# A change to a kernel

A Trainium2 kernel in raw Bass. Each change is traced through the code before it is run; then its result is given, and at the end why.

## The inputs

From the reference program:

~~~python
D_MODEL = 1024
BATCH = 1
SEQ = 512
DEPTH = 2
CHUNK = 64
N_A_LAYERS = DEPTH // 2
N_B_LAYERS = DEPTH - N_A_LAYERS
A_HEADS = 8
A_KEY_DIM = 128
A_VAL_DIM = D_MODEL // A_HEADS
A_FORGET_DIM = A_HEADS * A_KEY_DIM
A_IN_DIM = 2 * A_FORGET_DIM + 2 * D_MODEL
B_HEADS = 16
B_HEAD_DIM = D_MODEL // B_HEADS
B_DIM = B_HEADS * B_HEAD_DIM
B_PAST_CHUNKS = 8
B_BAND = (B_PAST_CHUNKS + 1) * CHUNK
REL_CLIP = 256
N_REL = REL_CLIP + CHUNK
FFN_DIM = -(-8 * D_MODEL // (3 * 256)) * 256
NORM_EPS = 1e-6
N_MOD = 6
MASK_VALUE = -1e30
MIN_FORGET = 1e-30
DEPTH_2 = 1
D_INNER = D_MODEL
M_WIDTH = D_INNER // 2
M_HEADS = 4
M_HEAD_DIM = M_WIDTH // M_HEADS
H_WIDTH = D_INNER - M_WIDTH
H_GROUPS = 8
HYENA_ORDER = 2
N_DIR = 2
CHUNK_2 = 128
FILTER_EMB = 33
FILTER_HIDDEN = 64
N_SIN = 3
DECAY_TARGET = 1e-2
FAST_DECAY_PCT = 0.3
SLOW_DECAY_PCT = 1.5
D_FF = 4 * D_MODEL
N_GATE = 2 * N_DIR * M_HEADS
EPS = 1e-6
OFF_MQ = 0
OFF_MK = OFF_MQ + M_WIDTH
OFF_HV = OFF_MK + M_WIDTH
def setup_inputs(seed=0):
    out = dict(first_inputs(seed))
    for name, value in second_inputs(seed + 1).items():
        if name != "x":
            out[name + "_2"] = value
    return out
def setup_inputs(seed=0):
    import zlib
    import numpy as np
    out = dict(_drawn_inputs(seed))
    spreads = {}
    factors = {'norm_mix': 6.774,
     'norm_ffn': 4.657,
     'a_out_norm': 7.838,
     'kv_norm': 8.0,
     'b_rel_bias': 2.927}
    for name, (base, spread) in spreads.items():
        noise = np.random.default_rng([zlib.crc32(name.encode()), seed]).standard_normal(out[name].shape)
        drawn = base * np.exp(spread * noise) if base else spread * noise
        out[name] = __import__('jax').numpy.asarray(drawn.astype(out[name].dtype))
    for name, factor in factors.items():
        out[name] = (out[name] * factor).astype(out[name].dtype)
    return out
~~~

## The kernel

This version passes the check below. Parts that the changes do not touch are left out, as marked.

~~~python
import math
from contextlib import ExitStack
import concourse.bass as bass
from concourse import mybir
F32 = mybir.dt.float32
F32R = mybir.dt.float32r
I8 = mybir.dt.int8
ALU = mybir.AluOpType
ACT = mybir.ActivationFunctionType
AX = mybir.AxisListType
P = 128
SEQ = 512
D = 1024
KC = D // P
TB = SEQ // P
SLOT = 2048
A_HEADS = 8
B_HEADS = 16
HD = D // B_HEADS
REL_CLIP = 256
CHUNK = 64
FFN = 2816
M_HEADS = 4
# ... lines 24 to 30 left out
MASK_VALUE = -1e30
# ... lines 32 to 44 left out
FFN_CH = FFN // P
MLP_CH = D_FF // P
FFN_G = FFN_CH // 2
# ... lines 48 to 53 left out
    def w(label, n, mods=0):
# ... lines 55 to 57 left out
    def one(label, i, mods=0):
# ... lines 59 to 63 left out
    for idx, (label, i) in enumerate(A_SLOTS):
# ... lines 65 to 99 left out
PAIR_STEPS = 10
HEAD_START = [16, 35, 46, 58, 70, 90, 101, 114, 125]
def plan_heads():
    at = {}
    for h in range(A_HEADS):
        first, gap = HEAD_START[h], HEAD_START[h + 1] - HEAD_START[h]
# ... lines 106 to 130 left out
SCALES = {SC1_0: (0, "norm_mix0"), SC2_0: (1, "norm_ffn0"), KSC: (2, "kv_norm"), SC1_1: (3, "norm_mix1"), SC2_1: (4, "norm_ffn1")}
MODS_MIX0, MODS_FFN0, MODS_OUT0, MODS_KV, MODS_ALL = range(5)
MOD_POINTS = [(M_DIRECT, 2), (M_POOLED, 5), (24, 6), (52, 13), (NM, NVMOD)]
assert sum(b <= W_AT[("fo0", 0)] - 1 for b in M_BEFORE) == 24
# ... lines 135 to 148 stand in the diff
                used[W_AT[slots[(i + 1) // (n // len(slots)) - 1]]] = events[0]
    def part(slot):
        events[0] += 1
        used[W_AT[slot]] = events[0]
    out("filt", 3, "dve")
    for o in (0, 1):
        out(f"taps{o}", 2 * TB, "dve")
        out(f"spec{o}", 4, "act", slots=[("spec", 2 * o)])
        out(f"spec{o}", 5, "act", slots=[("spec", 2 * o + 1)])
    for label, i in A_SLOTS:
# ... lines 159 to 173 left out
            if g:
                out(f"fo{layer}_{g - 1}", 8, "dve", 1, [(f"fo{layer}", g - 1)])
    ffn("0")
    out("kk", 8, "act", slots=[("kk", i) for i in range(4)])
# ... lines 178 to 185 stand in the diff
    part(("mv", 0))
    out("mv", 4, "act", slots=[("mv", 1)])
    out("mo", 4, "act", slots=[("mo", 0), ("mo", 1)])
    out("h2", 12, "dve", slots=[("h2", i) for i in range(6)])
    for o in (0, 1):
        for f in range(4):
            out(f"fa{o}_{f}", 1, "act", slots=[("dft", 4 * o)] if f == 3 else ())
            out(f"fb{o}_{f}", 1, "dve", slots=[("dft", 4 * o + 1)] if f == 3 else ())
        part(("dft", 4 * o + 2))
        out(f"iy{o}", 4, "dve", slots=[("dft", 4 * o + 3)])
    out("wo2", 8, "dve", slots=[("wo2", i) for i in range(4)])
    for g in range(MLP_G + 1):
        if g < MLP_G:
# ... lines 199 to 218 stand in the diff
def build(nc, A, stop=None):
    hi_ring, raw_ring = 2, 3
    ctx = ExitStack()
    with ctx:
# ... lines 223 to 226 left out
        bank = [ctx.enter_context(nc.psum_tensor(f"bank{i}", [P, SEQ], F32)) for i in range(8)]
# ... lines 228 to 230 left out
        u_hi = sb("u_hi", [P, KC, SEQ], F32R)
        u_lo = sb("u_lo", [P, KC, SEQ], F32R)
        g_hi = sb("g_hi", [P, NG, SEQ], F32R)
        g_lo = sb("g_lo", [P, NG, SEQ], F32R)
# ... lines 235 to 237 left out
        macc = sb("macc", [P, MRING, 256])
# ... lines 239 to 242 left out
        ident = sb("ident", [P, P])
# ... lines 244 to 247 left out
        scr = sb("scr", [P, 8, SEQ])
# ... lines 249 to 263 left out
        def view(ap, *dims):
            letters = "abcd"[:len(dims)]
            return ap.rearrange(f"p ({' '.join(letters)}) -> p {' '.join(letters)}", **dict(zip(letters, dims)))
        ar = Arena()
# ... lines 268 to 280 left out
        ar = Arena()
# ... lines 282 to 290 left out
        zf = scr[:, 2, :]
        ar = Arena()
        ff_s = view(ar(2 * SEQ), 2, SEQ)
        ff_h = view(ar(2 * SEQ), 2, SEQ)
        Facc = view(ar(KC * SEQ), KC, SEQ)
        ar = Arena()
        b_k = view(ar(KC * SEQ), KC, SEQ)
        b_q = view(ar(KC * SEQ), KC, SEQ)
# ... lines 299 to 310 stand in the diff
        m_v = view(ar(TB * HW), TB, HW)
        m_og = view(ar(M_HEADS * SEQ), M_HEADS, SEQ)
        m_w = view(ar(4 * 1280), 4, 1280)
        m_tri = view(ar(2 * P), 2, P)
        m_sel = view(ar(M_HEADS * P), M_HEADS, P)
        cv = view(ar(2 * SEQ), 2, SEQ)
# ... lines 317 to 328 left out
        ar = Arena(M_HEADS * SEQ)
# ... lines 330 to 342 left out
        product = sem("product")
        free = {"act": sem("out_free_act"), "dve": sem("out_free_dve")}
# ... lines 345 to 348 left out
        rel_in = [rel_in0, rel_in1]
        rel_ready, mask_ready, taps_in = sem("rel_ready"), sem("mask_ready"), sem("taps_in")
# ... lines 351 to 354 left out
        u_t, u_h, u_l = sem("u_t"), sem("u_h"), sem("u_l")
        g_h, g_l = sem("g_h"), sem("g_l")
# ... lines 357 to 362 left out
        at_s, at_sc, at_mx, at_e, at_p, at_tr, at_pt, at_o = (
            sem(x) for x in ("at_s", "at_sc", "at_mx", "at_e", "at_p", "at_tr", "at_pt", "at_o"))
# ... lines 365 to 385 left out
        def free_of(n):
            who, value = FREES[n]
            return free[who], value
        def used(label, i):
            return USED[W_AT[(label, i)]]
# ... lines 391 to 398 left out
        def finished(name, c):
            first = {"ffn0": "wo0", "kv": f"fo0_{FFN_G - 1}", "ffn1": "wo1", "final": f"fo1_{FFN_G - 1}", "post2": "wo2",
                     "mlp_post2": f"mout{MLP_G - 1}"}
            if name == "mix0":
                return x_in, 16
# ... lines 404 to 409 stand in the diff
            return ap.rearrange("p (n two m) -> p n two m", two=2, m=m)[:, :, 1, :]
        @block.sync
        def _(sp):
            sp.dma_start(vec[:, :], A["vec"]).then_inc(vec_in, 16)
            sp.dma_start(f_w1[0:FE, :], A["filt_w1"]).then_inc(filt_in, 16)
            sp.dma_start(f_z[0:FE, :], A["filt_z"]).then_inc(filt_in, 16)
            sp.dma_start(f_w2[0:FH, :, :], A["filt_w23"]).then_inc(filt_in, 16)
            where = []
            w = m = 0
            for s, item in enumerate(STREAM):
# ... lines 420 to 427 left out
                if item[0] == "W":
                    src = A["wts"][W_SOURCE[w]]
                    where.append(("W", w))
                    w += 1
                else:
                    src = A["wts"][M_SOURCE + m]
                    where.append(("M", m))
                    m += 1
                sp.dma_start(raw[s % raw_ring][:, :], src).then_inc(raw_in[s % raw_ring], 16)
            sp.wait_ge(h_upd, 24)
            sp.dma_start(A["out"].rearrange("(c p) t -> p c t", p=P), H[:, :, :]).then_inc(out_done, 16)
            sp.wait_ge(out_done, 16)
        @block.gpsimd
        def _(pl):
# ... lines 442 to 446 left out
            def sum_mods():
                pl.wait_ge(u_l, U_FFN0 + KC)
                for m in range(M_POOLED, NM):
                    s = M_STREAM[m]
                    src = raw[s % raw_ring]
# ... lines 452 to 458 left out
                    pl.tensor_tensor(macc[:, m % MRING, :], src[:, 0:256], src[:, 256:512], ALU.add).then_inc(m_pooled, 1)
# ... lines 460 to 463 left out
            pl.dma_start(f_w4[0:FH, :], A["filt_w4"]).then_inc(taps_in, 16)
            pl.dma_start(win, A["window"]).then_inc(taps_in, 16)
            pl.dma_start(f_bias[0:1, :], A["filt_bias"]).then_inc(taps_in, 16)
            pl.dma_start(ident[:, :], A["ident"]).then_inc(taps_in, 16)
            pl.dma_start(masks, A["masks"]).then_inc(mask_in, 16)
            pl.wait_ge(mask_in, 16)
            pl.tensor_copy(a_mask, masks.rearrange("p (l t) -> p l t", l=NLEV)).then_inc(mask_ready, 1)
            sum_mods()
            pl.wait_ge(*finished("kv", KC - 1))
# ... lines 473 to 479 stand in the diff
                    pl.wait_ge(rel_in[g % 2], 16 * (g // 2 + 1))
                    pl.memset(b_T[0:CHUNK, g % 2, SEQ - CHUNK:SEQ], MASK_VALUE).then_inc(rel_ready, 1)
            pl.wait_ge(*finished("final", KC - 1))
            pl.dma_start(m_tri, A["tri"]).then_inc(m_in, 16)
            pl.dma_start(m_sel[0:M_HEADS, :, :], A["sel"]).then_inc(m_in, 16)
            pl.wait_ge(m_in, 32)
            def mask_of(h):
                for d in range(2):
                    pl.wait_ge(ml_w, 2 * h + d + 1)
                    for i in range(TB):
                        c = m_off[d][i] + (0 if d == 0 else i * P)
                        w = m_w[:, 2 * (h % 2) + d, c:c + P]
                        last = pl.tensor_tensor(w, w, m_tri[:, d, :], ALU.mult)
                    last.then_inc(ml_m, 1)
# ... lines 494 to 522 left out
        def _(pe):
            events = [0]
            def three(out, lh, ll, rh, rl, start, stop):
                pe.matmul(out, lh, rh, start=start, stop=False, skip_group_check=True)
                pe.matmul(out, lh, rl, start=False, stop=False, skip_group_check=True)
                return pe.matmul(out, ll, rh, start=False, stop=stop, skip_group_check=True)
            def complete(mm, n=None, slot=None):
                mm.then_inc(product, 1)
                events[0] += 1
# ... lines 532 to 540 stand in the diff
                return w, w_hi[w % hi_ring], w_lo[w % hi_ring]
            def mods(w):
                for m in range(M_DIRECT, NM):
                    if M_BEFORE[m] == w:
                        pe.wait_ge(*summed(m))
# ... lines 546 to 552 left out
            def direct_mod(m):
                s = M_STREAM[m]
                src = raw[s % raw_ring]
# ... lines 556 to 563 left out
            def wait_u(count):
                pe.wait_ge(u_l, count)
            def slot_std(label, i, first, count, nout=2, hook=None):
                w, hi, lo = weights(label, i)
                banks = [claim(first + j) for j in range(nout)]
                for k in range(KC):
                    wait_u(count + k + 1)
                    for j in range(nout):
                        c = k * 256 + j * P
                        mm = three(banks[j][:, :], hi[:, c:c + P], lo[:, c:c + P], u_hi[:, k, :], u_lo[:, k, :],
                                   k == 0, k == KC - 1)
                        if k == KC - 1:
                            complete(mm, first + j, w if j == nout - 1 else None)
                    if hook:
                        hook(k)
                mods(w)
            def slot_tok(label, i, first, count, hook=None):
                w, hi, lo = weights(label, i)
                for kk in range(4):
                    k = 4 * (i % 2) + kk
                    wait_u(count + k + 1)
# ... lines 585 to 591 stand in the diff
                        elif kk == 3 and j == 3:
                            complete(mm, slot=w)
                        if hook and j % 2:
                            hook(2 * kk + j // 2)
                mods(w)
            def slot_four(label, i, first, hi_src, lo_src, ready, start=True, stop=True):
                w, hi, lo = weights(label, i)
                if start:
                    for j in range(4):
                        claim(first + j)
                for k in range(4):
# ... lines 603 to 609 stand in the diff
                        elif k == 3 and j == 3:
                            complete(mm, slot=w)
                mods(w)
            def slot_out(label, g, first, gcount):
                w, hi, lo = weights(label, g)
                for j in range(8):
                    b = claim(first + j)
                    for k in range(2):
                        pe.wait_ge(g_l, gcount + 2 * g + k + 1)
# ... lines 619 to 650 left out
            for o in (0, 1):
# ... lines 652 to 661 left out
                first = FIRST[f"spec{o}"]
# ... lines 663 to 669 left out
                w, hi, lo = weights("spec", 2 * o + 1)
# ... lines 671 to 681 left out
            def gram_bank(j):
                if j >= 2:
                    who, value = gram_free(j - 2)
# ... lines 685 to 710 left out
            def head_out(h):
# ... lines 712 to 719 left out
                for t in range(TB):
                    pe.matmul(b[:, t * P:(t + 1) * P], v[:, t, :], a_p[:, h % 2, t, :], start=(t == 0), stop=False,
                              skip_group_check=True)
# ... lines 723 to 725 left out
                for t in (0, 1):
                    mm = pe.matmul(b[:, 256:512], v[:, t, :], a_off[:, 256 + t * 256:512 + t * 256], start=False, stop=(t == 1),
                                   skip_group_check=True)
# ... lines 729 to 755 left out
            def ffn(layer, ucount, gcount):
                for g in range(FFN_G + 1):
                    if g < FFN_G:
                        for i in (2 * g, 2 * g + 1):
                            slot_std(f"fi{layer}", i, FIRST[f"fi{layer}_{i}"], ucount)
                    if g:
                        slot_out(f"fo{layer}", g - 1, FIRST[f"fo{layer}_{g - 1}"], gcount)
            norm("ffn0")
            ffn("0", U_FFN0, G_FFN0)
            norm("kv")
            for i in range(4):
# ... lines 767 to 814 stand in the diff
            norm("pre2")
            slot_std("mgate", 0, FIRST["mgate"], U_PRE2, nout=1)
            for i in range(4):
                slot_std("mqk", i, FIRST["mqk"] + 2 * i, U_PRE2)
                if i == 1:
                    pe.wait_ge(mg_rows, 1)
                    for what in range(2):
                        for d in range(2):
                            for j in range(TB):
                                c = (what * 8 + d * TB + j) * M_HEADS
                                rows = (gs if what == 0 else gt)[0:M_HEADS, d, j * P:(j + 1) * P]
# ... lines 826 to 833 left out
            pe.wait_ge(free["act"], FREES[FIRST["mv"] + 3][1])
            pe.wait_ge(cv_q, 8)
            pe.wait_ge(free["act"], FREES[FIRST["mo"] + 3][1])
# ... lines 837 to 897 left out
            for c in (10, 11):
                pe.wait_ge(*free_of(FIRST["h2"] + c))
# ... lines 900 to 903 left out
            for o in (0, 1):
                (wa, hi_a, lo_a), (wb, hi_b, lo_b) = weights("dft", 4 * o), weights("dft", 4 * o + 1)
                for f in range(4):
                    for name, w, hi, lo in (("fa", wa, hi_a, lo_a), ("fb", wb, hi_b, lo_b)):
                        n = FIRST[f"{name}{o}_{f}"]
                        b = claim(n)
                        for k in range(4):
                            pe.wait_ge(g_l, G_Z[o] + k + 1)
# ... lines 912 to 936 left out
        def _(act):
            fed = [0]
            def feed(upto):
                while fed[0] <= min(upto, NW - 1):
# ... lines 941 to 943 left out
                    if w >= hi_ring:
                        act.wait_ge(product, USED[w - hi_ring])
                    act.activation(w_hi[w % hi_ring][:, :], raw[s % raw_ring][:, :], ACT.Copy).then_inc(hi_done, 1)
                    fed[0] += 1
            def ahead(label, i):
# ... lines 949 to 955 stand in the diff
                for c in chunks:
                    act.wait_ge(*finished(name, c))
                    if 8 * MAIN[name] + c >= 2:
                        act.wait_ge(sq_add, 8 * MAIN[name] + c - 1)
                    act.activation(sq[c % 2], src[:, c, :], ACT.Square).then_inc(sq_done, 1)
            def root(n):
                act.wait_ge(n_col, n + 1)
                scale = 1.0 / P if 1 <= n <= A_HEADS else 1.0 / D
                act.activation(rt[:, 0:TB], bank[6][:, 0:TB], ACT.Sqrt, bias=zcol[:, 1:2], scale=scale).then_inc(n_root, 1)
            def upper_u(name, count, shift, reuse, between=None):
                fp = FROM_NORM[name]
                for c in range(KC):
                    act.wait_ge(u_t, fp + c + 1)
                    act.wait_ge(product, reuse(c))
                    act.activation(u_hi[:, c, :], tn[c % 4], ACT.Identity, bias=shift(c)).then_inc(u_h, 1)
# ... lines 971 to 981 left out
            act.activation(lbt[:, 1, :], lbt[:, 0, :], ACT.Exp).then_inc(lb_e, 1)
            act.dma_start(H[:, :, :], A["x"].rearrange("(c p) t -> p c t", p=P)).then_inc(x_in, 16)
# ... lines 984 to 987 left out
            for o in (0, 1):
                for t in range(TB):
                    for x in (0, 1):
                        act.wait_ge(tap_done, 8 * o + 2 * t + x + 1)
                        src = tap[:, 2 * x + t % 2, :]
                        if o:
                            act.wait_ge(product, used("spec", 1))
                        if o == x:
                            act.activation(g_hi[:, t, :], src, ACT.Copy).then_inc(g_h, 1)
                        else:
                            act.activation(u_hi[:, t + 4 * o, :], src, ACT.Copy).then_inc(u_h, 1)
# ... lines 999 to 1003 left out
                first = FIRST[f"spec{o}"]
                def spectrum(f):
# ... lines 1006 to 1014 left out
                    else:
# ... lines 1016 to 1018 left out
                        src, scale = (b[0:1, :], 1.0 / (2 * SEQ)) if f == 0 else (spec_ny[0:1, :], 1.0)
# ... lines 1020 to 1038 left out
            def do(events):
                for kind, h, step in events:
                    if kind == "columns":
                        root(1 + h)
                    if kind == "out":
                        step = PAIR_STEPS
# ... lines 1045 to 1085 left out
            def split_y(heads):
                for h in heads:
                    act.wait_ge(a_gated, h + 1)
                    act.wait_ge(product, used("g0", 3))
                    act.activation(u_hi[:, h, :], a_y[:, h, :], ACT.Copy).then_inc(u_h, 1)
# ... lines 1091 to 1094 left out
            def ffn(layer, ucount, gcount, sg):
                ahead_done = 0
                for g in range(FFN_G + 1):
                    if g < FFN_G:
                        for i in (2 * g, 2 * g + 1):
                            n = FIRST[f"fi{layer}_{i}"]
                            ahead(f"fi{layer}", i)
                            if i >= 2:
                                act.wait_ge(*free_of(FIRST[f"fi{layer}_{i - 2}"] + 1))
                            act.activation(ff_s[:, i % 2, :], read(n)[:, :], ACT.Silu).then_inc(sg_done, 1)
                            act.wait_ge(*free_of(n + 1))
                            if g >= 2:
                                act.wait_ge(product, used(f"fo{layer}", g - 2))
                            act.activation(g_hi[:, (gcount + i) % NG, :], ff_h[:, i % 2, :], ACT.Copy).then_inc(g_h, 1)
# ... lines 1109 to 1115 left out
            modulated("kv", U_KV, KSC, KSH, lambda c: used("fi0", FFN_CH - 1))
            for i in range(4):
                ahead("kk", i)
                for j in (0, 1):
                    evacuate(FIRST["kk"] + 2 * i + j, b_k[:, 2 * i + j, :])
            for i in range(4):
                ahead("vv", i)
                if i % 2:
# ... lines 1124 to 1155 stand in the diff
            root(NORM["ffn1"])
            modulated("ffn1", U_FFN1, SC2_1, SH2_1, lambda c: used("wo1", 3))
            ffn("1", U_FFN1, G_FFN1, FFN_CH)
            squares("final", H)
            root(NORM["final"])
            squares("pre2", H)
            root(NORM["pre2"])
            plain("pre2", U_PRE2, "pre2", lambda c: used("fi1", FFN_CH - 1))
# ... lines 1164 to 1166 left out
            def query_key(c):
                act.wait_ge(*free_of(FIRST["mqk"] + c))
# ... lines 1169 to 1172 left out
            act.activation(gt[0:M_HEADS], gt[0:M_HEADS], ACT.Exp, scale=-1.0).then_inc(mg_e, 1)
            act.wait_ge(mg_e, 1)
            act.activation(gt[0:M_HEADS], gt[0:M_HEADS], ACT.Ln, bias=onec[0:M_HEADS, 0:1]).then_inc(mg_l, 1)
            for i in range(4):
# ... lines 1177 to 1183 left out
                if i == 2:
                    act.wait_ge(mg_tr, 1)
                    act.wait_ge(mg_cc, 1)
                    act.activation(m_em, bank[7][:, 32:64], ACT.Exp, scale=-1.0).then_inc(mg_cc, 1)
# ... lines 1188 to 1195 left out
            def weights_of(h):
                for d in range(2):
                    act.wait_ge(ml_a, 2 * h + d + 1)
                    w = m_w[:, 2 * (h % 2) + d, :]
                    act.activation(w, w, ACT.Exp, scale=-1.0).then_inc(ml_w, 1)
# ... lines 1201 to 1281 left out
            for g in range(MLP_G + 1):
                if g < MLP_G:
                    ahead("mi", g)
                    for i in (2 * g, 2 * g + 1):
                        n = FIRST[f"mi{g}"] + i % 2
                        if i >= 2:
                            act.wait_ge(*free_of(FIRST[f"mi{g - 1}"] + i % 2))
# ... lines 1289 to 1291 left out
                if g < MLP_G:
                    for i in (2 * g, 2 * g + 1):
                        n = FIRST[f"mi{g}"] + i % 2
                        act.wait_ge(*free_of(n))
                        if g >= 2:
                            act.wait_ge(product, used("mout", g - 2))
                        act.activation(g_hi[:, (G_MLP + i) % NG, :], ff_h[:, i % 2, :], ACT.Copy).then_inc(g_h, 1)
# ... lines 1299 to 1301 left out
        def _(dve):
# ... lines 1303 to 1308 left out
            def take_mods(point):
                sums, vectors = MOD_POINTS[point]
                dve.wait_ge(mod_sum, sums)
                for e in range(MOD_POINTS[point - 1][1] if point else 0, vectors):
                    b0 = VEC["mod_b0"][0] + e * KC
                    dve.tensor_tensor(modc[:, e * KC:(e + 1) * KC], bank[7][:, e * KC:(e + 1) * KC], vec[:, b0:b0 + KC],
                                      ALU.add).then_inc(mod_col, 1)
                    if e in SCALES:
                        idx, gain = SCALES[e]
                        dve.wait_ge(mod_col, e + 1)
                        dve.scalar_tensor_tensor(acol[:, idx * KC:(idx + 1) * KC], modc[:, e * KC:(e + 1) * KC], 1.0, vcols(gain),
                                                 ALU.add, ALU.mult).then_inc(acol_done, 1)
# ... lines 1321 to 1325 left out
                    dve.tensor_tensor(w_lo[w % hi_ring][:, :], raw[W_STREAM[w] % raw_ring][:, :], w_hi[w % hi_ring][:, :].bitcast(F32),
                                      ALU.subtract).then_inc(lo_done, 1)
                    fed[0] += 1
            def ahead(label, i):
# ... lines 1330 to 1336 stand in the diff
            def lower_g(n, src):
                dve.wait_ge(g_h, n + 1)
                dve.tensor_tensor(g_lo[:, n % NG, :], src, g_hi[:, n % NG, :].bitcast(F32), ALU.subtract).then_inc(g_l, 1)
            def add_square(name, c):
# ... lines 1341 to 1346 left out
                else:
                    dve.wait_ge(sq_add, 8 * k + c)
                    dve.tensor_tensor(ssum, ssum, sq[c % 2], ALU.add).then_inc(sq_add, 1)
# ... lines 1350 to 1352 left out
            def on_diagonal(dst, col):
                return dve.tensor_tensor(dst, ident[:, :].unsqueeze(1).broadcast_to((P, TB, P)),
                                         col.unsqueeze(2).broadcast_to((P, TB, P)), ALU.mult)
            def factors(n):
# ... lines 1357 to 1360 left out
                on_diagonal(diag, rc[:, 0:TB]).then_inc(n_diag, 1)
            def normalised(name, n, count, gain, shift=None):
# ... lines 1363 to 1365 left out
                def lower(c):
                    dve.wait_ge(u_h, count + c + 1)
                    hi = u_hi[:, c, :].bitcast(F32)
# ... lines 1369 to 1372 left out
                    ins.then_inc(u_l, 1)
                for c in range(KC):
                    if c >= 4:
                        dve.wait_ge(u_l, count + c - 3)
# ... lines 1377 to 1390 left out
            def sum_mod(m, k):
                s = M_STREAM[m]
                src, acc = raw[s % raw_ring], macc[:, m % MRING, :]
# ... lines 1394 to 1423 left out
            def lower_taps(o, t):
                for x in (0, 1):
                    src = tap[:, 2 * x + t % 2, :]
# ... lines 1427 to 1430 left out
            for o in (0, 1):
                for t in range(TB):
                    first = FIRST[f"taps{o}"] + 2 * t
# ... lines 1434 to 1537 left out
            def ffn(layer, gcount, sg, gate, mixer, after):
# ... lines 1539 to 1541 left out
                for g in range(FFN_G + 1):
                    if g < FFN_G:
                        for i in (2 * g, 2 * g + 1):
# ... lines 1545 to 1548 left out
                            dve.tensor_tensor(ff_h[:, i % 2, :], ff_s[:, i % 2, :], read(n + 1)[:, :], ALU.mult).then_inc(free["dve"], 1)
                    else:
                        lag(FFN_CH - 1)
                    if g:
                        if g == 1 and layer == "0":
                            take_mods(MODS_OUT0)
                        for c in range(KC):
                            before = FIRST[mixer] if g == 1 else FIRST[f"fo{layer}_{g - 2}"]
# ... lines 1557 to 1563 left out
            modulated("ffn0", NORM["ffn0"], U_FFN0, SC2_0, SH2_0)
            ffn("0", G_FFN0, 0, G2_0, "wo0", "kv")
            add_square("kv", KC - 1)
            factors(NORM["kv"])
            take_mods(MODS_KV)
            modulated("kv", NORM["kv"], U_KV, KSC, KSH)
            for label in ("kk", "vv"):
                for i in range(4):
# ... lines 1572 to 1613 stand in the diff
                    residual("wo1", c, G1_1, free_of(FIRST[f"fo0_{FFN_G - 1}"] + c))
                    if c:
                        add_square("ffn1", c - 1)
            add_square("ffn1", KC - 1)
            factors(NORM["ffn1"])
            modulated("ffn1", NORM["ffn1"], U_FFN1, SC2_1, SH2_1)
            ffn("1", G_FFN1, FFN_CH, G2_1, "wo1", "final")
# ... lines 1621 to 1631 left out
            def outer_taps(n, c, count):
# ... lines 1633 to 1636 left out
                dve.scalar_tensor_tensor(y[:, 0:SEQ - 1], b[:, 1:SEQ], vec[:, w + 40 + c:w + 40 + c + 1], y[:, 0:SEQ - 1],
                                         ALU.mult, ALU.add).then_inc(free["dve"], 1)
            ahead("mgate", 0)
            dve.wait_ge(*free_of(FIRST["mgate"]))
# ... lines 1641 to 1643 left out
            rows = [x[0:M_HEADS] for x in (gi, gf, gt, gs)]
# ... lines 1645 to 1648 left out
            for i in range(4):
# ... lines 1650 to 1652 left out
                if i == 0:
# ... lines 1654 to 1662 left out
                    dve.tensor_tensor(r_t, r_t, r_i, ALU.add).then_inc(mg_rows, 1)
# ... lines 1664 to 1832 left out
W_SOURCE, PACKED = [], []
# ... lines 1834 to 1838 left out
M_SOURCE = len(PACKED)
def pack(inputs):
# ... lines 1841 to 1889 left out
    def rows(w, g):
        return by_rows(w[256 * g:256 * (g + 1)], 2)
    def slot(label, i):
# ... lines 1893 to 1911 left out
        src = {"wo0": f["a_w_out"][0], "kk": kv[:, :D], "qq": f["b_w_q"][0], "wo1": f["b_w_o"][0], "mqk": w2, "mo": w2[:, 3072:],
# ... lines 1913 to 1949 left out
def kernel(**inputs):
# ... lines 1951 to 1954 left out
    arrays, A = {}, {}
    for name, a in pack(inputs).items():
        a = np.ascontiguousarray(a)
        arrays[f"in_{name}"] = a
        A[name] = nc.dram_tensor(f"in_{name}", a.shape, mybir.dt.from_np(a.dtype), kind="ExternalInput").ap()
    A["out"] = nc.dram_tensor("out", (D, SEQ), F32, kind="ExternalOutput").ap()
# ... lines 1961 to 1963 left out
~~~

## The check

Each version is built for the chip and then run in the instruction-level simulator with its race detector on. The run must end, and the outputs must be finite and agree with the reference within bounds. A version can fail by a data race, a semaphore race, a deadlock, NaN or inf, wrong values, a read of memory that it has not written, or a refusal by the build. The simulator fills memory that was never written with NaN and refuses most reads of bytes that still belong to an earlier tile.

## Change 1, to the kernel above

~~~diff
--- before.py
+++ after.py
@@ -135,14 +135,18 @@
 assert sum(b <= W_AT[("kk", 0)] for b in M_BEFORE) == 52
 def plan_outputs():
     first, ready, frees, used = {}, [], [], {}
+    places, before, last = [], [], {}
     count = {"act": 0, "dve": 0}
     events = [0]
-    def out(label, n, who, share=1, slots=()):
+    def out(label, n, who, share=1, slots=(), banks=None):
         first.setdefault(label, len(ready))
         for i in range(n):
             if i % share == 0:
                 count[who] += 1
             frees.append((who, count[who]))
+            places.append(banks[i % len(banks)] if banks else len(places) % 4)
+            before.append(last.get(places[-1]))
+            last[places[-1]] = len(places) - 1
             events[0] += 1
             ready.append(events[0])
             if slots and (i + 1) % (n // len(slots)) == 0:
@@ -178,8 +182,8 @@
     for i in (0, 1):
         part(("vv", 2 * i))
         out(f"vv{i}", 4, "act", slots=[("vv", 2 * i + 1)])
-    out("qq", 8, "act", slots=[("qq", i) for i in range(4)])
-    out("wo1", 8, "dve", slots=[("wo1", i) for i in range(4)])
+    out("qq", 8, "act", slots=[("qq", i) for i in range(4)], banks=(0, 1))
+    out("wo1", 8, "dve", slots=[("wo1", i) for i in range(4)], banks=(0, 1, 2, 3))
     ffn("1")
     out("mgate", 1, "act", slots=[("mgate", 0)])
     out("mqk", 8, "dve", slots=[("mqk", i) for i in range(4)])
@@ -199,20 +203,21 @@
             out(f"mi{g}", 2, "dve", 1, [("mi", g)])
         if g:
             out(f"mout{g - 1}", 8, "dve", 1, [("mout", g - 1)])
-    return first, ready, frees, used
-FIRST, READY, FREES, USED = plan_outputs()
+    return first, ready, frees, used, places, before
+FIRST, READY, FREES, USED, PLACE, BEFORE = plan_outputs()
 GRAM_PER_HEAD = 11
 def gram_free(j):
     h, i = divmod(j, GRAM_PER_HEAD)
     return ("dve", NLEV * h + i + 1) if i < NLEV else ("act", (GRAM_PER_HEAD - NLEV) * h + i - NLEV + 1)
+PAIRS = B_HEADS // 2
 NORM = {"mix0": 0, "ffn0": 9, "kv": 10, "ffn1": 11, "final": 12, "pre2": 13, "post2": 14, "mlp_pre2": 15, "mlp_post2": 16}
 MAIN = {"mix0": 0, "ffn0": 1, "kv": 2, "ffn1": 3, "final": 4, "pre2": 5, "post2": 6, "mlp_pre2": 7, "mlp_post2": 8}
-U_SPEC, U_MIX0, U_YA, U_FFN0, U_KV, U_MIX1, U_O, U_FFN1, U_PRE2 = 0, 8, 16, 24, 32, 40, 48, 56, 64
-U_Y = [72, 80]
-U_MIX2, U_MLP = 88, 96
-G_SPEC, G_FFN0, G_FFN1 = 0, 8, 8 + FFN_CH
-G_Z = [8 + 2 * FFN_CH, 12 + 2 * FFN_CH]
-G_MLP = 16 + 2 * FFN_CH
+U_SPEC, U_MIX0, U_YA, U_FFN0, U_KV, U_MIX1, U_O, U_FFN1, U_PRE2 = 0, 8, 16, 24, 32, 40, 48, 52, 60
+U_Y = [68, 76]
+U_MIX2, U_MLP = 84, 92
+G_SPEC, G_FFN0, G_O, G_FFN1 = 0, 8, 8 + FFN_CH, 12 + FFN_CH
+G_Z = [12 + 2 * FFN_CH, 16 + 2 * FFN_CH]
+G_MLP = 20 + 2 * FFN_CH
 NG = 4
 MRING = 6
 FROM_NORM = {"mix0": 0, "ffn0": 8, "kv": 16, "mix1": 24, "ffn1": 32, "pre2": 40, "mlp_pre2": 48}
@@ -299,12 +304,12 @@
         b_v = view(ar(TB * D), TB, D)
         b_T = view(ar(2 * SEQ), 2, SEQ)
         b_off = [0, 128, 384, 768]
-        b_s = [ar(1280), scr[:, 4:7, :].rearrange("p a b -> p (a b)")[:, 0:1280]]
-        b_pt = scr[:, 0:4, :]
-        b_mx = ar(8)
-        b_sm = ar(8)
-        b_rc = ar(8)
-        b_dg = view(ar(2 * TB * P), 2, TB, P)
+        b_s = [ar(1280), ar(1280), macc[:, :, :].rearrange("p a b -> p (a b)")[:, 0:1280]]
+        pt_row, pt_words = 384, 3 * 384 + SEQ
+        b_pt = [scr[:, :, :].rearrange("p a b -> p (a b)")[:, x * pt_words:(x + 1) * pt_words] for x in (0, 1)]
+        b_mx = ar(16)
+        b_sm = ar(16)
+        b_rc = ar(16)
         ar = Arena()
         m_qk = view(ar(8 * SEQ), 8, SEQ)
         m_h = m_qk[:, 0:M_HEADS, :]
@@ -404,6 +409,10 @@
             if name in ("pre2", "mlp_pre2"):
                 return h_upd, (0 if name == "pre2" else 8) + c + 1
             return free_of(FIRST[first[name]] + c)
+        def pair_event(h, j):
+            return 8 * (h // 2) + 2 * j + h % 2
+        def o_ready(pc):
+            return (g_l, G_O + pc + 1) if pc < 4 else (u_l, U_O + pc - 3)
         def left_half(ap, m):
             return ap.rearrange("p (n two m) -> p n two m", two=2, m=m)[:, :, 0, :]
         def right_half(ap, m):
@@ -473,7 +482,7 @@
             for h in range(B_HEADS + 1):
                 if h < B_HEADS:
                     if h >= 2:
-                        pl.wait_ge(at_sc, 4 * (h - 1))
+                        pl.wait_ge(at_sc, pair_event(h - 2, TB - 1) + 1)
                     pl.dma_start(b_T[:, h % 2, :], A["rel"][h]).then_inc(rel_in[h % 2], 16)
                 if h:
                     g = h - 1
@@ -532,9 +541,9 @@
                 assert n is None or READY[n] == events[0], (n, READY[n], events[0])
                 assert slot is None or USED[slot] == events[0], (slot, USED[slot], events[0])
             def claim(n):
-                if n >= 4:
-                    pe.wait_ge(*free_of(n - 4))
-                return bank[n % 4]
+                if BEFORE[n] is not None:
+                    pe.wait_ge(*free_of(BEFORE[n]))
+                return bank[PLACE[n]]
             def weights(label, i):
                 w = W_AT[(label, i)]
                 pe.wait_ge(lo_done, w + 1)
@@ -585,7 +594,7 @@
                     for j in range(4):
                         if k == 0:
                             claim(first + j)
-                        mm = three(bank[(first + j) % 4][:, :], u_hi[:, k, j * P:(j + 1) * P], u_lo[:, k, j * P:(j + 1) * P],
+                        mm = three(bank[PLACE[first + j]][:, :], u_hi[:, k, j * P:(j + 1) * P], u_lo[:, k, j * P:(j + 1) * P],
                                    hi[:, kk * 512:(kk + 1) * 512], lo[:, kk * 512:(kk + 1) * 512], k == 0, k == KC - 1)
                         if k == KC - 1:
                             complete(mm, first + j, w if j == 3 else None)
@@ -603,7 +612,7 @@
                     pe.wait_ge(*ready(k))
                     for j in range(4):
                         c = k * 512 + j * P
-                        mm = three(bank[(first + j) % 4][:, :], hi[:, c:c + P], lo[:, c:c + P], hi_src[:, k, :], lo_src[:, k, :],
+                        mm = three(bank[PLACE[first + j]][:, :], hi[:, c:c + P], lo[:, c:c + P], hi_src[:, k, :], lo_src[:, k, :],
                                    start and k == 0, stop and k == 3)
                         if k == 3 and stop:
                             complete(mm, first + j, w if j == 3 and i >= 0 else None)
@@ -767,48 +776,94 @@
                 slot_std("kk", i, FIRST["kk"] + 2 * i, U_KV)
             for i in range(4):
                 slot_tok("vv", i, FIRST[f"vv{i // 2}"], U_KV)
-            for i in range(4):
-                slot_std("qq", i, FIRST["qq"] + 2 * i, U_MIX1)
-            pe.wait_ge(free["act"], FREES[FIRST["qq"] + 7][1])
-            def scores(h):
-                for j in range(TB):
-                    if h:
-                        pe.wait_ge(at_sc, 4 * (h - 1) + j + 1)
-                    n = (j + 1) * P
+            def query_steps(i):
+                w, hi, lo = weights("qq", i)
+                banks = [claim(FIRST["qq"] + 2 * i + j) for j in range(2)]
+                for k in range(KC):
+                    wait_u(U_MIX1 + k + 1)
+                    for j in range(2):
+                        c = k * 256 + j * P
+                        mm = three(banks[j][:, :], hi[:, c:c + P], lo[:, c:c + P], u_hi[:, k, :], u_lo[:, k, :],
+                                   k == 0, k == KC - 1)
+                        if k == KC - 1:
+                            complete(mm, FIRST["qq"] + 2 * i + j, w if j else None)
+                    yield
+            def out_steps(i):
+                w, hi, lo = weights("wo1", i)
+                banks = [claim(FIRST["wo1"] + 2 * i + j) for j in range(2)]
+                for k in range(KC):
+                    pe.wait_ge(*o_ready(k))
+                    oh, ol = (x[:, (G_O + k) % NG, :] for x in (g_hi, g_lo)) if k < 4 else (x[:, k, :] for x in (u_hi, u_lo))
+                    for j in range(2):
+                        c = k * 256 + j * P
+                        mm = three(banks[j][:, :], hi[:, c:c + P], lo[:, c:c + P], oh, ol, k == 0, k == KC - 1)
+                        if k == KC - 1:
+                            complete(mm, FIRST["wo1"] + 2 * i + j, w if j else None)
+                    yield
+            def scores(g, j):
+                if j == 0:
+                    pe.wait_ge(*free_of(FIRST["qq"] + g))
+                n = (j + 1) * P
+                for h in (2 * g, 2 * g + 1):
+                    e = pair_event(h, j)
+                    if e >= 2:
+                        pe.wait_ge(at_sc, e - 1)
                     r = (h % 2) * HD
-                    pe.matmul(bank[j][:, 0:n], b_q[r:r + HD, h // 2, j * P:n], b_k[r:r + HD, h // 2, 0:n],
+                    pe.matmul(bank[2 + h % 2][:, 0:n], b_q[r:r + HD, g, j * P:n], b_k[r:r + HD, g, 0:n],
                               start=True, stop=True).then_inc(at_s, 1)
-            def turn(h):
-                pe.wait_ge(at_p, h + 1)
-                for j in range(TB):
-                    n = 4 * h + j
-                    if n >= 2:
-                        pe.wait_ge(at_pt, n - 1)
-                    for i in range(j + 1):
-                        c = b_off[j] + i * P
-                        mm = pe.matmul(bank[4 + j % 2][:, i * P:(i + 1) * P], b_s[h % 2][:, c:c + P], b_dg[:, h % 2, j, :],
-                                       start=True, stop=True)
-                    mm.then_inc(at_tr, 1)
-            def weighted(h):
-                pe.wait_ge(at_pt, 4 * (h + 1))
-                r = (h % 2) * HD
-                if h % 2 == 0 and h >= 4:
-                    pe.wait_ge(u_l, U_O + h // 2 - 1)
+            def turn(h, j):
+                n = 4 * h + j
+                pe.wait_ge(at_p, n + 1)
+                if n >= 2:
+                    pe.wait_ge(at_pt, n - 1)
+                for i in range(j + 1):
+                    c = b_off[j] + i * P
+                    mm = pe.transpose(bank[4 + j % 2][:, i * P:(i + 1) * P], b_s[h % 3][:, c:c + P], ident[:, :])
+                mm.then_inc(at_tr, 1)
+            def weighted(g):
+                pe.wait_ge(at_pt, 8 * (g + 1))
+                if g >= 2:
+                    pe.wait_ge(*o_ready(g - 2))
                 for i in range(TB):
-                    mm = pe.matmul(bank[6 + h // 2 % 2][r:r + HD, i * P:SEQ], b_v[:, i, h * HD:(h + 1) * HD], b_pt[:, i, i * P:SEQ],
-                                   start=(i == 0), stop=(i == 3), skip_group_check=True)
+                    for x in (0, 1):
+                        h = 2 * g + x
+                        c = i * pt_row + i * P
+                        mm = pe.matmul(bank[6 + g % 2][x * HD:(x + 1) * HD, i * P:SEQ], b_v[:, i, h * HD:(h + 1) * HD],
+                                       b_pt[x][:, c:c + SEQ - i * P], start=(i == 0), stop=(i == 3), skip_group_check=True)
                 mm.then_inc(at_o, 1)
+            for step in query_steps(0):
+                pass
             pe.wait_ge(mod_col, NVMOD)
             pe.wait_ge(*released(NORM["kv"]))
-            scores(0)
-            scores(1)
-            for h in range(B_HEADS):
-                turn(h)
-                if h + 2 < B_HEADS:
-                    scores(h + 2)
-                weighted(h)
-            for i in range(4):
-                slot_std("wo1", i, FIRST["wo1"] + 2 * i, U_O)
+            pe.wait_ge(*free_of(FIRST["vv1"] + 3))
+            steps = query_steps(1)
+            for j in range(TB):
+                scores(0, j)
+                next(steps)
+            for g in range(PAIRS):
+                if g in (1, 3):
+                    steps = query_steps(2 + g // 2)
+                if g == 6:
+                    steps = out_steps(0)
+                for j in range(TB):
+                    turn(2 * g, j)
+                    if g + 1 < PAIRS:
+                        scores(g + 1, j)
+                    if g < 5 or g == 6:
+                        next(steps)
+                if g in (0, 2, 4):
+                    assert next(steps, None) is None
+                for j in range(TB):
+                    turn(2 * g + 1, j)
+                    if g == 7 and j < 2:
+                        next(steps)
+                weighted(g)
+            for step in steps:
+                pass
+            pe.wait_ge(at_sc, 4 * B_HEADS)
+            for i in range(1, 4):
+                for step in out_steps(i):
+                    pass
             norm("ffn1")
             ffn("1", U_FFN1, G_FFN1)
             norm("final")
@@ -949,7 +1004,7 @@
                 feed(W_AT[(label, i)] + hi_ring - 1)
             def read(n):
                 act.wait_ge(product, READY[n])
-                return bank[n % 4]
+                return bank[PLACE[n]]
             def evacuate(n, dst, func=ACT.Copy, **kw):
                 act.activation(dst, read(n)[:, :], func, **kw).then_inc(free["act"], 1)
             def squares(name, src, chunks=range(KC)):
@@ -1124,32 +1179,47 @@
                     for j in range(TB):
                         evacuate(FIRST[f"vv{i // 2}"] + j, b_v[:, j, (i // 2) * 512:(i // 2 + 1) * 512])
             modulated("mix1", U_MIX1, SC1_1, SH1_1, lambda c: used("vv", 3))
-            for i in range(4):
-                ahead("qq", i)
-                for j in (0, 1):
-                    evacuate(FIRST["qq"] + 2 * i + j, b_q[:, 2 * i + j, :])
-            def exponential(h, j):
-                x = 4 * (h % 2) + j
-                act.wait_ge(at_mx, 4 * h + j + 1)
-                s = b_s[h % 2][:, b_off[j]:b_off[j] + (j + 1) * P]
-                act.activation(s, s, ACT.Exp, bias=b_mx[:, x:x + 1], accum_out=b_sm[:, x:x + 1]).then_inc(at_e, 1)
+            def queries(i):
+                for c in (2 * i, 2 * i + 1):
+                    evacuate(FIRST["qq"] + c, b_q[:, c, :])
+            def exponentials(g, j):
+                for h in (2 * g, 2 * g + 1):
+                    x = 4 * (h % 4) + j
+                    act.wait_ge(at_mx, pair_event(h, j) + 1)
+                    s = b_s[h % 3][:, b_off[j]:b_off[j] + (j + 1) * P]
+                    act.activation(s, s, ACT.Exp, bias=b_mx[:, x:x + 1], accum_out=b_sm[:, x:x + 1]).then_inc(at_e, 1)
+            def turned_weights(h, j):
+                act.wait_ge(at_tr, 4 * h + j + 1)
+                if h >= 2:
+                    act.wait_ge(at_o, h // 2)
+                a = (h % 2) * pt_words + j * P
+                rows = scr[:, :, :].rearrange("p a b -> p (a b)")[:, a:a + (j + 1) * pt_row]
+                src = bank[4 + j % 2][:, 0:(j + 1) * P].rearrange("p (i q) -> p i q", q=P)
+                act.activation(rows.rearrange("p (i r) -> p i r", r=pt_row)[:, :, 0:P], src, ACT.Copy).then_inc(at_pt, 1)
+            ahead("qq", 0)
+            queries(0)
+            ahead("qq", 1)
             for j in range(TB):
-                exponential(0, j)
-            for h in range(B_HEADS):
-                if h:
-                    act.wait_ge(at_o, h)
-                    if h % 2 == 0:
-                        pc = h // 2 - 1
-                        act.wait_ge(product, used("qq", 3))
-                        act.activation(u_hi[:, pc, :], bank[6 + pc % 2][:, :], ACT.Copy).then_inc(u_h, 1)
+                exponentials(0, j)
+            for g in range(PAIRS):
                 for j in range(TB):
-                    act.wait_ge(at_tr, 4 * h + j + 1)
-                    b = bank[4 + j % 2][:, 0:(j + 1) * P].rearrange("p (i q) -> p i q", q=P)
-                    act.activation(b_pt[:, 0:j + 1, j * P:(j + 1) * P], b, ACT.Copy).then_inc(at_pt, 1)
-                    if h + 1 < B_HEADS:
-                        exponential(h + 1, j)
-            act.wait_ge(at_o, B_HEADS)
-            act.activation(u_hi[:, 7, :], bank[7][:, :], ACT.Copy).then_inc(u_h, 1)
+                    turned_weights(2 * g, j)
+                    if g + 1 < PAIRS:
+                        exponentials(g + 1, j)
+                if g in (0, 2, 4):
+                    queries(1 + g // 2)
+                if g in (1, 3):
+                    ahead("qq", 2 + g // 2)
+                if g == 5:
+                    ahead("wo1", 0)
+                for j in range(TB):
+                    turned_weights(2 * g + 1, j)
+                act.wait_ge(at_o, g + 1)
+                if g < 4:
+                    act.activation(g_hi[:, (G_O + g) % NG, :], bank[6 + g % 2][:, :], ACT.Copy).then_inc(g_h, 1)
+                else:
+                    act.wait_ge(product, used("qq", 3))
+                    act.activation(u_hi[:, g, :], bank[6 + g % 2][:, :], ACT.Copy).then_inc(u_h, 1)
             for i in range(4):
                 ahead("wo1", i)
                 squares("ffn1", H, (2 * i, 2 * i + 1))
@@ -1330,7 +1400,7 @@
                 feed(W_AT[(label, i)] + hi_ring - 1)
             def read(n):
                 dve.wait_ge(product, READY[n])
-                return bank[n % 4]
+                return bank[PLACE[n]]
             def lower_u(n, k, src):
                 dve.wait_ge(u_h, n + 1)
                 dve.tensor_tensor(u_lo[:, k, :], src, u_hi[:, k, :].bitcast(F32), ALU.subtract).then_inc(u_l, 1)
@@ -1572,42 +1642,54 @@
                     ahead(label, i)
             take_mods(MODS_ALL)
             modulated("mix1", NORM["kv"], U_MIX1, SC1_1, SH1_1)
-            for i in range(4):
-                ahead("qq", i)
-            def scores(h):
-                def maximum(j):
-                    x = 4 * (h % 2) + j
-                    dve.wait_ge(at_sc, 4 * h + j + 1)
-                    dve.tensor_reduce(b_mx[:, x:x + 1], b_s[h % 2][:, b_off[j]:b_off[j] + (j + 1) * P], AX.X, ALU.max,
+            ahead("qq", 0)
+            def maxima(g, j):
+                for h in (2 * g, 2 * g + 1):
+                    x = 4 * (h % 4) + j
+                    dve.wait_ge(at_sc, pair_event(h, j) + 1)
+                    dve.tensor_reduce(b_mx[:, x:x + 1], b_s[h % 3][:, b_off[j]:b_off[j] + (j + 1) * P], AX.X, ALU.max,
                                       negate=True).then_inc(at_mx, 1)
-                dve.wait_ge(rel_ready, h + 1)
+            def scaled(g):
                 for j in range(TB):
                     n = (j + 1) * P
-                    dve.wait_ge(at_s, 4 * h + j + 1)
-                    if h >= 2:
-                        dve.wait_ge(at_tr, 4 * (h - 2) + j + 1)
-                    y = SEQ - P - j * P
-                    dve.scalar_tensor_tensor(b_s[h % 2][:, b_off[j]:b_off[j] + n], bank[j][:, 0:n], HD ** -0.5,
-                                             b_T[:, h % 2, y:y + n], ALU.mult, ALU.add).then_inc(at_sc, 1)
+                    for h in (2 * g, 2 * g + 1):
+                        if j == 0:
+                            dve.wait_ge(rel_ready, h + 1)
+                        dve.wait_ge(at_s, pair_event(h, j) + 1)
+                        if h >= 3:
+                            dve.wait_ge(at_tr, 4 * (h - 3) + j + 1)
+                        y = SEQ - P - j * P
+                        dve.scalar_tensor_tensor(b_s[h % 3][:, b_off[j]:b_off[j] + n], bank[2 + h % 2][:, 0:n], HD ** -0.5,
+                                                 b_T[:, h % 2, y:y + n], ALU.mult, ALU.add).then_inc(at_sc, 1)
                     if j:
-                        maximum(j - 1)
-                maximum(TB - 1)
-            scores(0)
-            scores(1)
-            def inverse_sums(h):
-                x = 4 * (h % 2)
-                dve.wait_ge(at_e, 4 * (h + 1))
+                        maxima(g, j - 1)
+                maxima(g, TB - 1)
+            def normalise(h):
+                x = 4 * (h % 4)
+                dve.wait_ge(at_e, pair_event(h, TB - 1) + 1)
                 link(dve.reciprocal(b_rc[:, x:x + 4], b_sm[:, x:x + 4]))
-                on_diagonal(b_dg[:, h % 2, :, :], b_rc[:, x:x + 4]).then_inc(at_p, 1)
-            inverse_sums(0)
-            for h in range(B_HEADS):
-                if h + 1 < B_HEADS:
-                    inverse_sums(h + 1)
-                if h + 2 < B_HEADS:
-                    scores(h + 2)
-                if h and h % 2 == 0:
-                    lower_u(U_O + h // 2 - 1, h // 2 - 1, bank[6 + (h // 2 - 1) % 2][:, :])
-            lower_u(U_O + 7, 7, bank[7][:, :])
+                for j in range(TB):
+                    s = b_s[h % 3][:, b_off[j]:b_off[j] + (j + 1) * P]
+                    dve.tensor_scalar(s, s, b_rc[:, x + j:x + j + 1], None, ALU.mult).then_inc(at_p, 1)
+            def lower_o(g):
+                if g < 4:
+                    lower_g(G_O + g, bank[6 + g % 2][:, :])
+                else:
+                    lower_u(U_O + g - 4, g, bank[6 + g % 2][:, :])
+            scaled(0)
+            ahead("qq", 1)
+            for g in range(PAIRS):
+                normalise(2 * g)
+                normalise(2 * g + 1)
+                if g + 1 < PAIRS:
+                    scaled(g + 1)
+                if g in (1, 3):
+                    ahead("qq", 2 + g // 2)
+                if g == 5:
+                    ahead("wo1", 0)
+                if g:
+                    lower_o(g - 1)
+            lower_o(PAIRS - 1)
             for i in range(4):
                 ahead("wo1", i)
                 for c in (2 * i, 2 * i + 1):
~~~

### Trace

1. The hunks in order.
 - `plan_outputs`: adds `banks=`, `places` and `before`. `qq` gets banks 0,1 and `wo1` gets banks 0..3.
 - Constants: new `PAIRS` and `G_O`; the `U_*`, `G_*` counts shift.
 - Buffers: `b_s` gets three slots (the third in `macc`), `b_pt` becomes two packed regions in `scr`, the columns grow to 16, `b_dg` goes.
 - Helpers: `pair_event` and `o_ready`.
 - Pool: the wait on `at_sc` before the `b_T` load becomes `pair_event(h - 2, TB - 1) + 1`.
 - PE: `claim`, `slot_tok` and `slot_four` use `PLACE`/`BEFORE`. Attention runs by head pairs, with scores in banks 2,3, transposes in 4,5, output in 6,7, and `qq`/`wo1` steps interleaved.
 - ACT: `read`, `queries`, `exponentials`, `turned_weights`, and output to `g_hi` or `u_hi`.
 - DVE: `read`, `maxima`, `scaled`, `normalise`, `lower_o`.

2. Bank plan. Without `banks`, `len(places) % 4` equals n % 4, as before. `qq` output n takes bank 0 or 1, and its `BEFORE` is the last user of that bank. `wo1` 0,1 reuse banks 0,1 after `qq` 6,7. `wo1` 2,3 use banks 2,3, where `BEFORE` does not know the score traffic. `pe.wait_ge(at_sc, 4 * B_HEADS)` = 64 stands before `out_steps(1)`, and 16 heads × 4 give 64. The first scores in banks 2,3 follow `free_of(FIRST["vv1"] + 3)`. This closes.

3. Counts. FFN_CH = 22. `G_O` = 30 with four chunks, so `G_FFN1` = 34, `G_Z` = 56 and 60, `G_MLP` = 64. Only four O chunks now go to `u`, so U_FFN1 = 52 and the rest fall by 4: 60, 68, 76, 84, 92. `o_ready(4)` is `u_l` 49 and `lower_u(U_O + 0, 4, ...)` makes it. These agree.

4. `b_pt` geometry. Row i is read at 384i + 128i for 512 − 128i words: [0,512), [512,896), [1024,1280), [1536,1664). `turned_weights` writes block (i, j) at 128j + 384i, which is the same place. For x = 1, j = 3 the slice is 2048 to 3584, inside 4096. No overlap. Reuse by head 2 waits for `at_o` 1, which follows both heads' reads. `macc` needs 1280 of 1536 words, and `take_mods(MODS_ALL)` precedes its first use as `b_s[2]`.

5. Transposes. Input is fp32 in SBUF, `ident` is fp32 in SBUF, output is fp32 in PSUM; the Trainium skill's PSUM page permits transposes that write the input dtype. Banks alternate 4,5, and `at_pt >= n - 1` means transpose n−2 was evacuated. `ident` was loaded for the norm diagonals long before.

6. Query generators. `query_steps(1)` has 8 yields: 4 before the loop and 4 in g = 0. `query_steps(2)` runs in g = 1,2 and `query_steps(3)` in g = 3,4. `scores(2, ...)` in g = 1 needs `qq` output 2, evacuated by ACT's `queries(1)` at g = 0. `scores(6, ...)` in g = 5 needs `queries(3)` at ACT g = 4. In order. `ahead("qq", 1)` feeds `qq` 2 after `qq` 0 is used; no cycle there.

7. Steady state among PE, DVE and ACT. `scores(g+1, j)` needs `at_sc` for event e−2. DVE at head 2g+3 needs `at_tr` of head 2g, tile j, which PE issues just before `scores(g+1, j)`. ACT's `exponentials(g+1, 0)` needs `maxima(g+1, 0)`, issued after the j = 1 scaling, whose scores follow `turn(2g, 1)`. That turn needs only the previous head's evacuations. No cycle among these three.

8. The Pool side. The loop is, in order for each h:
 `pl.wait_ge(at_sc, pair_event(h - 2, TB - 1) + 1)` if h >= 2, then `pl.dma_start(b_T[:, h % 2, :], ...)`, then, if h, with g = h − 1, `pl.wait_ge(rel_in[g % 2], ...)` and the `memset(...).then_inc(rel_ready, 1)`.
 As a guard on `b_T` the count is right: `pair_event(0, 3) + 1` = 0 + 6 + 0 + 1 = 7, the last read of head 0's table. Does the same wait delay something that the DVE needs sooner?
 - h = 0: load head 0's table.
 - h = 1: load head 1's table; wait for `rel_in[0]`, memset for g = 0, `rel_ready` = 1.
 - h = 2: wait for `at_sc` >= 7. Only behind it come the load of head 2 and the memset for g = 1, which would make `rel_ready` = 2.

9. DVE `scaled(0)`, first trips. j = 0, h = 0: `dve.wait_ge(rel_ready, 1)` is met, `at_s` >= 1 is met, the result raises `at_sc` to 1. j = 0, h = 1: `dve.wait_ge(rel_ready, h + 1)` asks for 2. It stands inside `if j == 0`, so before any j = 1 work. `at_sc` cannot pass 1 until it is met. Pool waits for 7 before it makes that 2. Both printed waits are unconditional, and Pool issues its own stream in order.
 The old code did not meet this. Pool at h = 2 waited for `at_sc` 4, and old `scores(0)` made all four with only `rel_ready` 1. The pair order moved head 1's first tile ahead of head 0's remaining three, while Pool's order still puts the wait for head 0 ahead of head 1's memset. The only printed increment of `rel_ready` is that memset.

10. Effect on the others. PE issues scores for (0, 0), events 0 and 1. For (h = 0, j = 1), e = 2 waits `at_sc` >= 1, met. For (h = 1, j = 1), e = 3 waits `at_sc` >= 2 and stops. ACT needs `at_mx` 1 for its first exponential, but `maxima(0, 0)` follows the j = 1 scaling, so it stops too. Nothing outside the cycle raises `at_sc` or `rel_ready`.

11. Later places. `weighted(g)` waits `o_ready(g - 2)`, produced by the DVE at iteration g−1. `wo1` 0 finishes after `weighted(7)`, so `squares("ffn1", ...)` does not overwrite `b_pt` early. `u_hi` chunks 4..7 wait for `used("qq", 3)`. No earlier fault appears in these.

12. Weighing. The buffers, banks and counts hold as far as printed. The cycle in steps 8 and 9 is certain on every schedule and is met at the first pair: DVE waits for `rel_ready` 2, Pool waits for `at_sc` 7. The forecast is a deadlock at the start of the second mixer's attention, before any value goes wrong.

Verdict before the run: it deadlocks (chance of passing: 3 in 100).

### Result

The version deadlocked.

~~~text
DeadlockException: Deadlock detected!
simulate(): machine quiescent with 53 timeline(s) still parked — deadlock:
  core 0 I-13999: parked on SemWait { wait: SyncWait { sync_type: semaphore, id: 161, ant_name: Some("at_mx"), wait_mode: sem_ge_imm, wait_value: Some(1), wait_reg: None }, receive_overhead_ns: 8 }
  core 0 I-17201: parked on SemWait { wait: SyncWait { sync_type: semaphore, id: 124, ant_name: Some("rel_ready"), wait_mode: sem_ge_imm, wait_value: Some(2), wait_reg: None }, receive_overhead_ns: 11 }
  core 0 I-306: parked on SemWait { wait: SyncWait { sync_type: semaphore, id: 104, ant_name: Some("lo_done"), wait_mode: sem_ge_imm, wait_value: Some(68), wait_reg: None }, receive_overhead_ns: 0 }
[cut]
~~~

## Trying a fix

Steps 8 and 9 found it: I-17201 is the DVE's wait for `rel_ready` 2, I-13999 the ACT's for `at_mx` 1. The Pool must make head 1's `memset` before its wait for `at_sc` 7; that count must stay, since it guards `b_T`. The message is cut.

~~~diff
--- before.py
+++ after.py
@@ -481,12 +481,12 @@
             pl.wait_ge(*finished("kv", KC - 1))
             for h in range(B_HEADS + 1):
+                if h:
+                    g = h - 1
+                    pl.wait_ge(rel_in[g % 2], 16 * (g // 2 + 1))
+                    pl.memset(b_T[0:CHUNK, g % 2, SEQ - CHUNK:SEQ], MASK_VALUE).then_inc(rel_ready, 1)
                 if h < B_HEADS:
                     if h >= 2:
                         pl.wait_ge(at_sc, pair_event(h - 2, TB - 1) + 1)
                     pl.dma_start(b_T[:, h % 2, :], A["rel"][h]).then_inc(rel_in[h % 2], 16)
-                if h:
-                    g = h - 1
-                    pl.wait_ge(rel_in[g % 2], 16 * (g // 2 + 1))
-                    pl.memset(b_T[0:CHUNK, g % 2, SEQ - CHUNK:SEQ], MASK_VALUE).then_inc(rel_ready, 1)
             pl.wait_ge(*finished("final", KC - 1))
             pl.dma_start(m_tri, A["tri"]).then_inc(m_in, 16)
~~~

`rel_ready` 2 now needs only the two unguarded loads. Afterwards `at_sc` 7 frees head 2's load and `memset`, and `at_sc` 8 frees head 3's; every later pair repeats this. Each `memset` still follows its own load, and each load follows the last read of its half of `b_T`. The counts are unchanged. The remaining risk is a fault in the pair pipeline or in left-out lines that the deadlock hid, since no attention value had been checked. Chance of passing: 87 in 100.

The patched version passed the check.

The run confirms that the patched order ends the deadlock and that the values agree with the reference; the patched version was not run on a chip. It is a cure: the waits that guard `b_T` stay, and so does the pair order. It gives up one overlap: head h's load is now issued only after head h − 1's load has landed and its `memset` has been issued. No other printed place needs the same mend.

## Why change 1 failed

The rule that decides the case comes from the code: each stream meets its waits in program order, so an increment that stands behind a wait cannot help to satisfy it. Before the change the head-by-head order protected the Pool loop: the old `scores(0)` raised `at_sc` to 4 with only `rel_ready` 1. A chip would hang on such unsatisfiable waits, as the Trainium skill's page on debugging hangs describes; not run there.

The trace in hindsight. The forecast was right, and steps 8 and 9 decided it.

Step 7 is false in "That turn needs only the previous head's evacuations". `turn(2g, 1)` has n = 8g + 1, so it waits for `at_pt` 8g and also for `at_p` 8g + 2, from the DVE's `normalise`. Its conclusion survives, since `normalise(2 * g)` comes before `scaled(g + 1)`.

Step 6's `ahead` claim rests on the slot order, which is left out, and on a `feed` body that is printed only in part; step 11's `squares` claim rests on where `sq` lies, also left out. The patched version keeps the pair, bank and count changes, so the run bears out the conclusions of steps 2 to 7 for the simulator.

To carry over. When a consumer loop is changed from one item at a time to interleaved pairs, replay the producer in its own program order. For each of the producer's waits, check that every signal of its own that the awaited count depends on stands before that wait.
